# A change to a kernel

A Trainium2 kernel in Tile. Each change is traced through the code before it is run; then its result is given, and at the end why.

## The inputs

From the reference program:

~~~python
D_MODEL = 1024
BATCH = 1
SEQ = 512
DEPTH = 2
CHUNK = 64
N_MIXERS = 2
HEAD_SIZE = 64
N_HEADS = D_MODEL // HEAD_SIZE
D_FF = 4 * D_MODEL
CONV_WIDTH = 3
D_DECAY_LORA = 64
D_AAA_LORA = 64
D_MV_LORA = 32
D_GATE_LORA = 160
N_CONV_LAYERS = (DEPTH + 1) // 2
N_RWKV_LAYERS = DEPTH // 2
N_VRES = max(N_RWKV_LAYERS - 1, 0)
N_MOD = 6
NORM_EPS = 1e-6
GN_EPS = 64e-5
kernel_name = "hybrid_shortconv_rwkv7_adaln_encoder"
_drawn_inputs = setup_inputs
def setup_inputs(seed: int = 0) -> dict:
    key = jax.random.key(seed)
    ks = iter(jax.random.split(key, 40))
    D = D_MODEL
    nrm = lambda shape, s: jax.random.normal(next(ks), shape, jnp.float32) * s
    uni = lambda shape, lo, hi: jax.random.uniform(next(ks), shape, jnp.float32, lo, hi)
    NC, NR, NV = N_CONV_LAYERS, N_RWKV_LAYERS, N_VRES
    return {
        "x": nrm((BATCH, SEQ, D), 1.0),
        "c": nrm((BATCH, D), 1.0),
        "norm_g": 1.0 + nrm((DEPTH, 2, D), 0.05),
        "final_g": 1.0 + nrm((D,), 0.05),
        "ada_w": nrm((DEPTH, D, N_MOD * D), 0.5 * D ** -0.5),
        "ada_b": nrm((DEPTH, N_MOD * D), 0.02),
        "conv_w_in": nrm((NC, D, 3 * D), D ** -0.5),
        "conv_w": nrm((NC, CONV_WIDTH, D), CONV_WIDTH ** -0.5),
        "conv_w_out": nrm((NC, D, D), D ** -0.5),
        "rw_mu": uni((NR, 6, D), 0.0, 1.0),
        "rw_w_rkv": nrm((NR, 3, D, D), D ** -0.5),
        "rw_w_o": nrm((NR, D, D), D ** -0.5),
        "rw_w0": uni((NR, D), -6.5, -1.5),
        "rw_w1": nrm((NR, D, D_DECAY_LORA), D ** -0.5),
        "rw_w2": nrm((NR, D_DECAY_LORA, D), 0.1 * D_DECAY_LORA ** -0.5),
        "rw_a0": nrm((NR, D), 0.1),
        "rw_a1": nrm((NR, D, D_AAA_LORA), D ** -0.5),
        "rw_a2": nrm((NR, D_AAA_LORA, D), 0.1 * D_AAA_LORA ** -0.5),
        "rw_g1": nrm((NR, D, D_GATE_LORA), D ** -0.5),
        "rw_g2": nrm((NR, D_GATE_LORA, D), D_GATE_LORA ** -0.5),
        "rw_k_k": 0.85 + nrm((NR, D), 0.05),
        "rw_k_a": 1.0 + nrm((NR, D), 0.05),
        "rw_r_k": nrm((NR, N_HEADS, HEAD_SIZE), 0.1),
        "rw_ln_w": 1.0 + nrm((NR, D), 0.05),
        "rw_ln_b": nrm((NR, D), 0.02),
        "rw_v0": 1.0 + nrm((NV, D), 0.1),
        "rw_v1": nrm((NV, D, D_MV_LORA), D ** -0.5),
        "rw_v2": nrm((NV, D_MV_LORA, D), 0.1 * D_MV_LORA ** -0.5),
        "mlp_w1": nrm((DEPTH, D, D_FF), D ** -0.5),
        "mlp_w2": nrm((DEPTH, D_FF, D), D_FF ** -0.5),
    }
def setup_inputs(seed=0):
    import zlib
    import numpy as np
    out = dict(_drawn_inputs(seed))
    spreads = {}
    factors = {'rw_w1': 8.0,
     'rw_w2': 8.0,
     'rw_a0': 8.0,
     'rw_a1': 8.0,
     'rw_a2': 8.0,
     'rw_k_k': 3.521,
     'rw_k_a': 3.091,
     'rw_ln_w': 8.0,
     'rw_ln_b': 29.266}
    for name, (base, spread) in spreads.items():
        noise = np.random.default_rng([zlib.crc32(name.encode()), seed]).standard_normal(out[name].shape)
        drawn = base * np.exp(spread * noise) if base else spread * noise
        out[name] = __import__('jax').numpy.asarray(drawn.astype(out[name].dtype))
    for name, factor in factors.items():
        out[name] = (out[name] * factor).astype(out[name].dtype)
    return out
~~~

## The kernel

This version passes the check below. Parts that the changes do not touch are left out, as marked.

~~~python
import math
from contextlib import ExitStack
from itertools import islice
import concourse.bass as bass
import concourse.tile as tile
from concourse import mybir
from concourse.masks import make_identity
from concourse._compat import with_exitstack
F32 = mybir.dt.float32
F32R = mybir.dt.float32r
AF = mybir.ActivationFunctionType
ALU = mybir.AluOpType
PSUM = bass.MemoryType.PSUM
DRAM = bass.MemoryType.DRAM
P = 128
D = 1024
T = 512
KB = D // P
NFF = 4
C0 = math.exp(-0.5)
NBIG, NTMP, NRAW, NCV = 34, 9, 2, 3
NPRE, NLAST, NFIRST, KCHAIN = 7, 3, 3, 2
NWARM = 3
MANUAL = {mybir.EngineType.PE}
RORDER = (4, 5, 6, 7, 0, 1, 2, 3)
MSTEP, SIDE = (6.75, 6.5, 5.75, 2.75), (1.5, 1.0, 2.6, 2.2)
FILLS = 1.463, 1.0
POSTW = 0.742
STATY = 0.155
BENG = None
PLAN = "TfffffnWWsKlWsfcWKscfWscKWscfnWscsUWcscLLXcBLLXXLLXXLLXXaGAX"
# ... lines 32 to 37 stand in the diff
GLD = 0
ORDERS = ('a b2 b v k l w z y i I4 I w c d', 'i a4 b3 a3 v2 a3 a v3 k I v b3 w1 b c1 l2 w e l3 y l z d2 d c', 'a1 i a6 o9 a2 a b1 o2 k I1 o b2 I b w1 v w z1 l e z2 c1 z y d c', 'i a2 o9 a4 o1 o1 a I1 k I1 I1 o1 w3 o v1 I3 I w1 w c1 b1 b2 v3 v y3 b c6 z5 y z3 c2 l3 l d z3 z e c', 'o')
NORM_EPS = 1e-6
GN_EPS = 64e-5
VEC = {n: i for i, n in enumerate(
    ["ng00", "ng01", "ng10", "ng11", "fg"]
    + [f"ab{l}{v}" for l in range(2) for v in range(6)]
    + ["cw0", "cw1", "cw2"] + [f"mu{i}" for i in range(6)]
    + ["w0", "a0", "kk", "ka", "rk", "lnw", "lnb"])}
NVEC = len(VEC)
@with_exitstack
def trunk(ctx: ExitStack, tc: tile.TileContext, x_in, vec_in, c_in, ada0, ada, cin_a, wmain,
          l1_in, g1_in, l2_in, g2_in, out, stop=None):
    nc = tc.nc
    V, A, G, PE = nc.vector, nc.scalar, nc.gpsimd, nc.tensor
    ENGS = dict(A=None, V=V, G=G)
    const = ctx.enter_context(tc.tile_pool(name="const", bufs=1))
    ps = ctx.enter_context(tc.tile_pool(name="ps", bufs=8, space=PSUM))
    dram = ctx.enter_context(tc.tile_pool(name="dram", bufs=1, space=DRAM))
# ... lines 57 to 61 left out
    def bank(shape=(P, T)):
        return ps.tile(list(shape), F32, tag="ps", name=f"ps{uid()}")
    def sm(shape, bufs=2):
        return const.tile(list(shape), F32, tag="s" + "_".join(map(str, shape)), name=f"sm{uid()}", bufs=bufs)
    def big(shape=(P, 2, T), dt=F32R):
# ... lines 67 to 69 left out
    def tmp(dt=F32):
        return pool.tile([P, T], dt, tag="t", name=f"t{uid()}", bufs=NTMP)
    def pair():
        t = big()
        return t[:, 0], t[:, 1]
    def blocks():
        t = [big(dt=F32) for _ in range(KB // 2)]
        return [t[k // 2][:, k % 2] for k in range(KB)]
    x = blocks()
    vec = const.tile([P, NVEC * KB], F32, name="vec")
    cj = pool.tile([P, 2, D], F32, tag="x2", name="cj", bufs=1)
    cb, junk = cj[:, 0], cj[:, 1]
    cr, cs = (big((P, D), F32) for _ in range(2))
    nc.sync.dma_start(cr, c_in.broadcast_to([P, D]))
    nc.sync.dma_start(vec, vec_in)
    for k in range(KB):
        nc.sync.dma_start(x[k], x_in[:, k * T:(k + 1) * T])
    def vv(n, k=None):
        o = VEC[n] * KB
        return vec[:, o:o + KB] if k is None else vec[:, o + k:o + k + 1]
    ident = const.tile([P, P], F32, name="ident")
    make_identity(nc, ident)
    ones = const.tile([P, P], F32, name="ones")
    G.memset(ones, 1.0)
    cmask = const.tile([P, T], F32, name="cmask")
    G.memset(cmask, 1.0)
    G.memset(cmask.rearrange("p (c t) -> p c t", t=64)[:, :, 0:1], 0.0)
    epsn = const.tile([P, 1], F32, name="epsn")
    G.memset(epsn, NORM_EPS)
    epsg = const.tile([P, 1], F32, name="epsg")
    G.memset(epsg, GN_EPS)
# ... lines 101 to 103 left out
    wst = dict(raw={}, cv={}, nraw=0, ncv=0, pos=0, behind=None)
    NW = wmain.shape[0]
    def split(dst_hi, dst_lo, src, eng=None):
        A.copy(dst_hi, src)
        return (eng or V).tensor_tensor(dst_lo, src, dst_hi.bitcast(F32), op=ALU.subtract)
    def raw(src, shape=(P, KB, P)):
        t = pool.tile(list(shape), F32, tag="raw", name=f"raw{uid()}", bufs=NRAW)
        ins = nc.sync.dma_start(t, src)
        if wst["behind"] is not None:
            behind(ins, wst["behind"])
        return t
    def w_raw(upto):
        while wst["nraw"] < min(upto, NW):
            i = wst["nraw"]
            wst["raw"][i] = raw(wmain[i].rearrange("p (k m) -> p k m", m=P))
            wst["nraw"] += 1
    def w_conv(upto, spare=False, eng=None):
        while wst["ncv"] < min(upto, NW):
            i = wst["ncv"]
            w_raw(i + 1)
            hi, lo = ((big if spare else wtile)((P, KB, P)) for _ in range(2))
            wst["last"] = split(hi, lo, wst["raw"].pop(i), G if spare else eng)
            wst["cv"][i] = (hi, lo)
            wst["ncv"] += 1
    def w_take(n):
        i = wst["pos"]
        wst["pos"] += n
        w_conv(i + n)
        return [wst["cv"].pop(i + q) for q in range(n)]
    def w_ahead():
        w_conv(wst["pos"] + NCV - 1)
        w_raw(wst["pos"] + NCV - 1 + NRAW - 1)
    FULL = slice(0, T)
    HALVES = [slice(0, T // 2), slice(T // 2, T)]
    def passes(dst, whi, wlo, ahi, alo, start, stop):
        PE.matmul(dst, whi, ahi, start=start, stop=False)
        PE.matmul(dst, whi, alo, start=False, stop=False)
        return PE.matmul(dst, wlo, ahi, start=False, stop=stop)
    def linear(n, acts, norm=None, more=0, each=lambda k, sl: None):
        ws = w_take(n)
        pt = [bank() for _ in range(n + more)]
        for sl in HALVES if norm else (FULL,):
            if more and sl.start:
                w_conv(wst["pos"] + more, eng=G)
                ws += w_take(more)
            for k in range(KB):
                if norm and sl.start:
                    norm.block(k, sl)
                each(k, sl)
                hi, lo = acts[k]
                for i in range(n):
                    passes(pt[i][:, sl], ws[i][0][:, k, :], ws[i][1][:, k, :], hi[:, sl], lo[:, sl],
                           k == 0, k == KB - 1)
                for i in range(n, len(ws)):
                    passes(pt[i], ws[i][0][:, k, :], ws[i][1][:, k, :], hi, lo, k == 0, k == KB - 1)
                if norm and sl.start == 0 and k == KCHAIN:
                    norm.chain(HALVES[1])
        w_ahead()
        return pt
    mods = {(l, v): const.tile([P, KB], F32, name=f"mod{l}{v}") for l in range(2) for v in range(6)}
    ada_units = [(l, v, m) for l in range(2) for v in ((2, 3, 4, 5) if l == 0 else range(6)) for m in range(KB)]
    ast = dict(raw={}, n=0, d=0)
    def ada_dot(l, v, m, w):
        return V.tensor_tensor_reduce(junk, w, cb, 1.0, vv(f"ab{l}{v}", m), ALU.mult, ALU.add, mods[l, v][:, m:m + 1])
    def ada_pump(n):
        for _ in range(n):
            if ast["n"] >= len(ada_units):
                return
            while ast["d"] < min(len(ada_units), ast["n"] + 2):
# ... lines 173 to 181 left out
    add = [None]
    def add_sq(acc, k, sl):
        if k == 0:
            A.activation(acc[:, sl], x[k][:, sl], AF.Square)
        else:
            w = sl.stop - sl.start
            t = tmp()
            A.activation(t[:, :w], x[k][:, sl], AF.Square)
            add[0] = V.tensor_tensor(acc[:, sl], acc[:, sl], t[:, :w], op=ALU.add)
    def new_acc():
        return tmp()
    def rstd_bcast(acc, sl):
        n = (sl.stop - sl.start) // P
        pt = bank((P, n))
        for i in range(n):
            o = sl.start + i * P
            PE.matmul(pt[:, i:i + 1], acc[:, o:o + P], ones[:, 0:1], start=True, stop=True)
        sd = sm((P, 4))
        A.activation(sd[:, :n], pt, AF.Sqrt, scale=1.0 / D, bias=epsn)
        V.reciprocal(sd[:, :n], sd[:, :n])
        dg = tmp().rearrange("p (n m) -> p n m", m=P)
        V.tensor_tensor(dg[:, :n, :], ident.unsqueeze(1).broadcast_to([P, n, P]),
                        sd[:, :n].unsqueeze(2).broadcast_to([P, n, P]), op=ALU.mult)
        pb = bank((P, n * P))
        PE.matmul(pb, ones, dg[:, :n, :], start=True, stop=True)
        return pb
    def h_block(k, sl, pb, g, sh, hi, lo=None):
        w = sl.stop - sl.start
        t = tmp()
        V.scalar_tensor_tensor(t[:, :w], x[k][:, sl], g[:, k:k + 1], pb, op0=ALU.mult, op1=ALU.mult)
        A.activation(hi[:, sl], t[:, :w], AF.Identity, bias=sh[:, k:k + 1])
        return lambda: V.scalar_tensor_tensor(lo[:, sl], t[:, :w], sh[:, k:k + 1], hi[:, sl].bitcast(F32),
                                              op0=ALU.add, op1=ALU.subtract)
    class Norm:
        def __init__(self, l, s, acc, split_h=True):
            self.l, self.s, self.acc, self.split_h, self.h, self.pb = l, s, acc, split_h, None, {}
        def chain(self, sl):
            l, s = self.l, self.s
            if self.h is None:
                self.g = const.tile([P, KB], F32, name=f"gs{l}{s}")
                V.scalar_tensor_tensor(self.g, mods[l, 3 * s + 1], 1.0, vv(f"ng{l}{s}"), op0=ALU.add, op1=ALU.mult)
                self.h = [pair() for _ in range(KB)] if self.split_h else blocks()
            self.pb[sl.start] = rstd_bcast(self.acc, sl)
        def start(self, k, sl):
            hl = self.h[k] if self.split_h else (self.h[k],)
            return h_block(k, sl, self.pb[sl.start], self.g, mods[self.l, 3 * self.s], *hl)
        def block(self, k, sl):
            rest = self.start(0, sl) if k == 0 else self.rest
            if k + 1 < KB:
                self.rest = self.start(k + 1, sl)
            rest()
    class FinalNorm:
        def __init__(self, acc):
            self.acc = acc
        def chain(self, sl):
            self.pb = rstd_bcast(self.acc, sl)
        def block(self, k, sl):
            w = sl.stop - sl.start
            t = tmp()
            V.scalar_tensor_tensor(t[:, :w], x[k][:, sl], vv("fg", k), self.pb, op0=ALU.mult, op1=ALU.mult)
            nc.sync.dma_start(out[:, k * T + sl.start:k * T + sl.stop], t[:, :w])
    def dump():
        for k in range(KB):
            nc.sync.dma_start(out[:, k * T:(k + 1) * T], x[k])
    def residual(pt, m, sl, gt):
        V.scalar_tensor_tensor(x[m][:, sl], pt[:, sl], gt[:, m:m + 1], x[m][:, sl], op0=ALU.mult, op1=ALU.add)
    def out_linear(acts, gt, nxt, side=lambda: None):
        n = NLAST
        for m in range(KB - n):
            pt = linear(1, acts)[0]
            residual(pt, m, FULL, gt)
            add_sq(nxt.acc, m, FULL)
            side()
        ws = w_take(n)
        def mm(pt, i, sl):
            for k in range(KB):
                passes(pt[:, sl], ws[i][0][:, k, :], ws[i][1][:, k, :], acts[k][0][:, sl], acts[k][1][:, sl],
                       k == 0, k == KB - 1)
        last_tiles(mm, gt, nxt)
    def last_tiles(mm, gt, nxt, spare=NFIRST):
        n = NLAST
        pt = [bank() for _ in range(n)]
        for sl in HALVES:
            for i in range(n):
                mm(pt[i], i, sl)
                if sl.start == 0 and i < spare:
                    w_conv(wst["pos"] + i + 1, True)
                residual(pt[i], KB - n + i, sl, gt)
                add_sq(nxt.acc, KB - n + i, sl)
                if sl.start:
                    for k in range(KB * i // n, KB * (i + 1) // n):
                        nxt.block(k, HALVES[0])
# ... lines 274 to 286 stand in the diff
                    hid.append(pair())
                    split(*hid[-1], r)
                    side()
            if q < NFF - 1:
                for m in range(KB):
                    residual(linear(1, hid)[0], m, FULL, gt)
                    side()
            else:
                nxt = mknext(new_acc())
                out_linear(hid, gt, nxt, side)
        return nxt
    warm = bank()
    def keep_warm(n, after=None):
        for _ in range(n):
            m = PE.matmul(warm, ones, cmask, start=True, stop=True)
            if after is not None:
                behind(m, after)
    arw = {}
    def ada_load(k):
        arw[k] = [big((P, D), F32) for _ in range(2)]
        for i in (1, 0):
            first = nc.sync.dma_start(arw[k][i], ada0[k, i])
        return first
    def weights(k):
# ... lines 311 to 313 left out
        A.copy(w[0], wr)
        return w, lambda: V.tensor_tensor(w[1], wr, w[0].bitcast(F32), op=ALU.subtract)
    g0 = const.tile([P, KB], F32, name="gs00")
    ada_load(0)
    with tc.manual_schedule(engines={mybir.EngineType.PE, mybir.EngineType.DVE, mybir.EngineType.Activation}):
        A.activation(cs, cr, AF.Sigmoid)
        V.tensor_tensor(cb, cr, cs, op=ALU.mult)
        keep_warm(NWARM)
        acc = new_acc()
        for k in range(KB):
            add_sq(acc, k, FULL)
            if k in (3, 5):
                keep_warm(2, add[0])
        A.activation(sm((P, 1)), epsn, AF.Sqrt)
        pm = bank((P, 4))
        for b in range(4):
            PE.matmul(pm[:, b:b + 1], acc[:, b * P:(b + 1) * P], ones[:, 0:1], start=True, stop=True)
        ada_dot(0, 1, 0, arw[0][1])
        keep_warm(1)
        sd = sm((P, 4))
        A.activation(sd, pm, AF.Sqrt, scale=1.0 / D, bias=epsn)
        V.reciprocal(sd, sd)
        pb = bank()
        dg = tmp()
        for b in range(4):
            c = slice(b * P, (b + 1) * P)
            V.tensor_scalar(dg[:, c], ident, sd[:, b:b + 1], None, op0=ALU.mult)
            PE.matmul(pb[:, c], ones, dg[:, c], start=True, stop=True)
# ... lines 342 to 344 left out
        pts = [bank() for _ in range(NPRE)]
        for k in range(KB):
            ada_dot(0, 0, k, arw[k][0])
            V.scalar_tensor_tensor(g0[:, k:k + 1], mods[0, 1][:, k:k + 1], 1.0, vv("ng00", k), op0=ALU.add,
                                   op1=ALU.mult)
            h.append(pair())
            lo = h_block(k, FULL, pb, g0, mods[0, 0], *h[k])
# ... lines 352 to 354 left out
            if k + 1 < KB:
                first = ada_load(k + 1)
                ada_dot(0, 1, k + 1, arw[k + 1][1])
            lo()
# ... lines 359 to 361 left out
            for a, b in ((whi, 0), (wlo, 0), (whi, 1)):
                for i in range(NPRE):
                    PE.matmul(pts[i], a[:, i * P:(i + 1) * P], h[k][b], start=k == 0 and a is whi and not b,
                              stop=k == KB - 1 and b == 1)
    wst["behind"] = first
    w_ahead()
    wst["behind"] = None
    ada_pump(1)
    ob = []
    for j in range(KB):
        pc, pv, pg = [pts[3 * j + i] if 3 * j + i < NPRE else linear(1, h)[0] for i in range(3)]
        cs = tmp()
        A.copy(cs, pc)
        u = tmp()
        V.tensor_tensor(u, cs, pv, op=ALU.mult)
        t = tmp()
        A.activation(t, u, AF.Identity, scale=vv("cw2", j))
        V.scalar_tensor_tensor(t[:, 1:], u[:, :T - 1], vv("cw1", j), t[:, 1:], op0=ALU.mult, op1=ALU.add)
        V.scalar_tensor_tensor(t[:, 2:], u[:, :T - 2], vv("cw0", j), t[:, 2:], op0=ALU.mult, op1=ALU.add)
        V.tensor_tensor(t, t, pg, op=ALU.mult)
        ob.append(pair())
        split(*ob[j], t)
        ada_pump(3)
    ada_until(0, 4)
    n01 = Norm(0, 1, new_acc())
    out_linear(ob, mods[0, 2], n01)
    if stop == "conv":
        return dump()
    blk = const.tile([P, P], F32, name="blk")
    G.memset(blk, 0.0)
    G.memset(blk[0:64, 0:64], 1.0)
    G.memset(blk[64:, 64:], 1.0)
    blkr = const.tile([P, P], F32R, name="blkr")
    V.tensor_copy(blkr, blk)
    sum2 = const.tile([64, 96], F32, name="sum2")
    for r in range(0, 64, 32):
        V.tensor_copy(sum2[r:r + 32].rearrange("p (m c) -> p m c", c=32),
                      ident[r:r + 32, r:r + 32].unsqueeze(1).broadcast_to([32, 3, 32]))
    cen = const.tile([P, P], F32, name="cen")
    V.scalar_tensor_tensor(cen, blk, -1.0 / 64, ident, op0=ALU.mult, op1=ALU.add)
    mk = const.tile([P, 2, P], F32, name="mk")
    G.memset(mk, 1.0)
    for i, op in ((0, ALU.is_gt), (1, ALU.is_ge)):
        G.affine_select(out=mk[:, i], in_=mk[:, i], pattern=[[1, P]], compare_op=op, fill=0.0, base=0,
                        channel_multiplier=-1)
    mask = const.tile([P, 2, 64], F32, name="mask")
    V.tensor_copy(mask[0:64], mk[0:64, :, 0:64])
    V.tensor_copy(mask[64:], mk[64:, :, 64:])
    omu = const.tile([P, 6, KB], F32, name="omu")
    V.tensor_scalar(omu.rearrange("p n k -> p (n k)"), vec[:, VEC["mu0"] * KB:(VEC["mu5"] + 1) * KB], -1.0, 1.0,
                    op0=ALU.mult, op1=ALU.add)
    half1 = const.tile([P, 1], F32, name="half1")
    G.memset(half1, 0.5)
    half = const.tile([P, 4, KB], F32, name="half")
    hka, oka, hw0, ha0 = (half[:, i] for i in range(4))
    for dst, n, f, o in ((hka, "ka", 0.5, 0.0), (oka, "ka", -0.5, 1.0), (hw0, "w0", 0.5, 0.0), (ha0, "a0", 0.5, 0.0)):
        V.tensor_scalar(dst, vv(n), f, o, op0=ALU.mult, op1=ALU.add)
    h = []
    def mix(n, k, sl, hi=None, lo=None, eng=None, split_now=True, eng_u=None):
        w = sl.stop - sl.start
        o = int(sl.start == 0)
        t = tmp()
        if eng_u is not None:
            eng_u.tensor_scalar(t[:, :w], h[k][:, sl], omu[:, n, k:k + 1], 0.0, op0=ALU.mult, op1=ALU.add)
        else:
            A.activation(t[:, :w], h[k][:, sl], AF.Identity, scale=omu[:, n, k:k + 1])
        def rest():
            V.scalar_tensor_tensor(t[:, o:w], h[k][:, sl.start + o - 1:sl.stop - 1], vv(f"mu{n}", k), t[:, o:w],
                                   op0=ALU.mult, op1=ALU.add)
            if hi is None:
                return t
            split(hi[:, sl], lo[:, sl], t[:, :w], eng)
        return rest() if split_now else rest
    class Mixed(Norm):
        def __init__(self, acc):
            super().__init__(1, 0, acc, split_h=False)
            self.xk = []
        def start(self, k, sl):
            if not self.xk:
                h[:] = self.h
                self.xk.extend(pair() for _ in range(KB))
            super().start(k, sl)
            return mix(2, k, sl, *self.xk[k], eng=G, split_now=False, eng_u=(V, None)[k % 2])
# ... lines 445 to 450 left out
    def by_row(dst, src, f, w):
        G.tensor_tensor(dst, src, f.unsqueeze(2).broadcast_to([P, KB, w]), op=ALU.mult)
# ... lines 453 to 476 left out
    def second_split(n):
        hi, lo = big((P, D)), big((P, D))
# ... lines 479 to 492 left out
    NCH = T // 64
# ... lines 494 to 505 left out
        (V.tensor_copy if KEYC[j] == "V" else A.copy)(kb[j][:, 0], pt)
        sq = ar[j][:, 0] if j in ar else kb[j][:, 1]
        A.activation(sq, pt, AF.Square, scale=vv("kk", j))
# ... lines 509 to 521 left out
    def inv_norms(j0, j1, after=None):
# ... lines 523 to 535 left out
    def beside(k, sl):
        mixed_products(lora, lw["wa0"][:, k], lw["wa1"][:, k], sl, k == 0, k == KB - 1, k)
    pts = linear(NFIRST, n10.xk, n10, NMORE, beside)
    for pt in pts:
        key(pt)
    gs = dram.tile([P, KB, T], F32, name="gs")
    sp = dram.tile([KB // 2, 2, P, 2 * T], F32, name="sp")
    with tc.manual_schedule(engines=MANUAL):
# ... lines 544 to 587 left out
        def scaled():
# ... lines 589 to 603 left out
            pb = bank()
# ... lines 605 to 618 left out
        def chunk_back(lag):
# ... lines 620 to 622 left out
            if not Xs:
                Xs.append(pool.tile([P, 2, 32, 32], F32, tag="x2", name="xs2", bufs=1))
# ... lines 625 to 751 left out
        He, Arb, BK, SV, pY, TI, Z = {}, {}, {}, {}, {}, {}, {}
        ob = [None] * KB
        def held(ins):
            behind(ins, gate[0])
# ... lines 756 to 775 left out
        vt, bo, vdone, xv = {}, {}, set(), []
        def v_tile(j):
            w_conv(wst["pos"] + 1)
            (whi, wlo), = w_take(1)
            pt = bank()
            for k in range(KB):
                passes(pt, whi[:, k, :], wlo[:, k, :], *xv[k], k == 0, k == KB - 1)
                yield 0.65
            w_ahead()
            if j % 2 == 0:
                t = big(dt=F32)
                vt[j], vt[j + 1] = t[:, 0], t[:, 1]
            held(A.copy(vt[j], pt))
            vdone.add(j)
        def values(g, p):
            j = 2 * g + p
            while j not in vdone:
                c = next(side)
                assert c >= 0
                yield c
            turned(j, 2, vt[j])
            yield 0.9
        def bonus(g, p):
            j = 2 * g + p
            pbn = bank()
            hi, lo = tmp(F32R), tmp(F32R)
            split(hi, lo, bo.pop(j), BENG)
            PE.matmul(pbn, blkr, hi, start=True, stop=False)
            PE.matmul(pbn, blkr, lo, start=False, stop=True)
            V.tensor_tensor(vt[j], vt[j], pbn, op=ALU.mult)
            yield 0.86
        def turned_blocks(g):
            t2 = TI[g] = big((P, 16, 64), F32)
            held(V.transpose(t2.rearrange("p u t -> p (u t)"), TT[g].rearrange("p u t -> p (u t)")))
            for o in (0, 64):
                G.memset(t2[o:o + 32, :, 32:], 0.0)
            yield 0
        def inverse_level(g):
            t2 = TI[g]
            pw = bank((P, 16, 32))
# ... lines 816 to 818 left out
            W1 = tmp().rearrange("p (u t) -> p u t", t=32)
            for o in (0, 64):
                A.copy(W1[o + 32:o + 64], pw[o + 32:o + 64])
            yield 1.0
            pt = bank((P, 16, 32))
# ... lines 824 to 826 left out
            for o in (0, 64):
                A.copy(t2[o + 32:o + 64, :, 0:32], pt[o + 32:o + 64])
            yield 1.0
        def corrected(g, p):
            z = Z.pop((g, p))
            if p == 0:
                Arb[g] = big((P, 2, NCH, 64), F32)
            for q in range(2):
                pz = bank((P, 4, 2, 64))
                cs = slice(4 * q, 4 * q + 4)
                for c in range(4):
# ... lines 838 to 840 left out
                    if c % 2:
                        yield 0.5
                for hh in range(2):
                    A.copy(BK[g, hh][rows_of(hh), p, cs], pz[rows_of(hh), :, 0])
                A.copy(Arb[g][:, p, cs], pz[:, :, 1])
        def turned(j, n, src):
            g, p = j // 2, j % 2
            pt = bank((P, 4, P))
# ... lines 849 to 853 left out
            for hh in range(2):
# ... lines 855 to 857 left out
                for par in range(2):
                    src = pt[rows_of(par), :, 64 * hh:64 * hh + 64]
                    held(A.copy(dst[:, :, par], src) if (hh ^ par) in TA[n] else V.tensor_copy(dst[:, :, par], src))
        def prestage(g, p):
# ... lines 862 to 864 left out
            bo[j] = tmp()
            V.scalar_tensor_tensor(bo[j], rt, vv("rk", j), kt, op0=ALU.mult, op1=ALU.mult)
            prb = bank((P, NCH, 64))
            for c in range(NCH):
# ... lines 869 to 871 left out
                if c % 4 == 3:
                    yield 0.85
            held(V.tensor_tensor(Z[g, p][:, :, 1], prb, mask[:, 1].unsqueeze(1).broadcast_to([P, NCH, 64]),
                                 op=ALU.mult))
            for q in range(2):
                pk = bank((P, 4, 2, 64))
                for c in range(4):
# ... lines 879 to 882 left out
                    if c % 2:
                        yield 0.67
                for hh in range(2):
                    o = rows_of(hh, True)
                    dst = H[hh][o].rearrange("p n (c t) -> p n c t", t=64)[:, :, 4 * q:4 * q + 4]
                    V.tensor_tensor(dst, pk[o].rearrange("p c n t -> p n c t"),
                                    mask[o].unsqueeze(2).broadcast_to([64, 2, 4, 64]), op=ALU.mult)
            kbv = kb[j].rearrange("p n (c t) -> p n c t", t=64)
            G.tensor_tensor(kbv, kbv, eend[g][:, p].unsqueeze(1).unsqueeze(3).broadcast_to([P, 2, NCH, 64]),
                            op=ALU.mult)
        def columns(g, p):
            j = 2 * g + p
            for n in range(2):
                turned(j, n, kb[j][:, 1 - n])
                yield 0.6
        outs_late, last_wc = [], [None]
        def step(g, c, ready):
            js = (2 * g, 2 * g + 1)
            H = lambda p, hh: He[js[p]] if hh == 0 else ar[js[p]]
            if c == 0:
                for p in range(2):
                    pY[js[p]] = bank()
            UV = pool.tile([P, 2, 2, 64], F32, tag="uv", name=f"uv{uid()}", bufs=3)
            for hh in range(2):
                o = rows_of(hh, True)
                A.copy(UV[o, hh], SV[g, hh][o, :, c])
            pt = bank((P, 2, 2, 64))
# ... lines 910 to 913 left out
            A.copy(UV[64:, 1], pt[64:, 0])
            if c == 0:
                gate[0] = wc
            for hh in range(2):
                if 0 < c < NCH - 1:
                    r = rows_of(hh)
                    G.tensor_tensor(SV[g, hh][r, :, c + 1], SV[g, hh][r, :, c],
                                    eend[g][r, :, c:c + 1].broadcast_to([64, 2, 64]), op=ALU.mult)
# ... lines 922 to 924 left out
            if outs_late:
                outs_late.pop(0)()
            yield
            if c < NCH - 1:
                for p in range(2):
                    for hh in range(2):
                        PE.matmul(pt[rows_of(hh), 1, p], BK[g, hh][:, p, c], UV[:, hh, p], start=True, stop=True)
                for hh in range(2):
                    r = rows_of(hh)
                    if c:
                        V.tensor_tensor(SV[g, hh][r, :, c + 1], SV[g, hh][r, :, c + 1], pt[r, 1], op=ALU.add)
                    else:
                        V.tensor_copy(SV[g, hh][r, :, c + 1], pt[r, 1])
            def outputs():
                for p in range(2):
                    for hh in range(2):
                        r = rows_of(hh)
                        PE.matmul(pY[js[p]][r, cuts[c]], SV[g, hh][:, p, c], H(p, hh)[:, 1, cuts[c]], start=True,
                                  stop=False)
                for p in range(2):
                    for hh in range(2):
                        r = rows_of(hh)
                        PE.matmul(pY[js[p]][r, cuts[c]], UV[r, hh, p], Arb[g][r, p, c], start=False, stop=True)
            outs_late.append(outputs)
# ... lines 949 to 1012 stand in the diff
        def weave(*gens):
            gens = list(gens)
            while gens:
                for gn in list(gens):
                    c = next(gn, None)
                    if c is None:
                        gens.remove(gn)
                    else:
                        yield c
        def order(g):
            parts = {"i": turned_blocks(g), "I": inverse_level(g)} if g < NG else {}
            if g > 1:
                parts["o"] = post(g - 2)
            for p in range(2 if g < NG else 0):
                parts["ab"[p]] = prestage(g, p)
                parts["vw"[p]] = values(g, p)
                parts["kl"[p]] = columns(g, p)
                parts["cd"[p]] = corrected(g, p)
                parts["yz"[p]] = bonus(g, p)
            def loads():
                if 2 <= g + 1 < NG:
                    gate[0] = last_wc[0]
                    even(g + 1)
                yield 0
            parts["e"] = loads()
            for e in ORDERS[g].split():
                if e[0] in parts:
                    yield from (islice(parts[e[0]], int(e[1:])) if e[1:] else parts[e[0]])
                elif e[0] == "w":
                    yield 0.6
        class Fill:
            def __init__(self, *gens):
                self.gens, self.left = list(gens), [0.0] * len(gens)
            def __call__(self, *budgets):
                for i, b in enumerate(budgets):
                    self.left[i] += b
                while True:
                    i = max(range(len(budgets)), key=lambda i: self.left[i] if self.gens[i] else -1e9)
                    if self.left[i] <= 0 or self.gens[i] is None:
                        return
                    c = next(self.gens[i], None)
                    if c is None:
                        self.gens[i] = None
                    elif c < 0:
                        self.left[i] = min(self.left[i], 0.0)
                    else:
                        self.left[i] -= c
        NG = KB // 2
        def x_back():
            xy = pool.tile([P, 2, 2, T], F32, tag="x2", name="xy", bufs=1)
            t = [xy[:, 0], xy[:, 1], big(dt=F32), big(dt=F32)]
            x[:] = [t[k // 2][:, k % 2] for k in range(KB)]
            for k in range(KB):
                held(nc.sync.dma_start(x[k], xs[:, k]))
            yield XWAIT
        nr, sub0 = KB - done["R"], subst[0]
        def beside_tile(i, mixes):
            while len(xv) < mixes:
                xv.append(pair())
                mix(3, len(xv) - 1, FULL, *xv[-1])
            if steps:
# ... lines 1074 to 1080 stand in the diff
                spill()
            gates()
            if j < 2:
                He[j] = big(dt=F32)
                nc.sync.dma_start(He[j][0:64], ar[j][0:64])
            beside_tile(i, KB * (i + 1) // nr)
        inverted()
        for i in range(NVEARLY):
            while len(vdone) <= i:
                next(side)
            beside_tile(nr + i, KB)
        assert not steps
        begin(0)
        Fill(order(0))(1e9)
        fill = Fill(None, side)
# ... lines 1096 to 1117 stand in the diff
    if stop == "mlp1":
        return dump()
_INS = ["x", "vec", "c", "ada0", "ada", "cin_a", "wmain", "l1", "g1", "l2", "g2"]
def _layout(inp):
    import numpy as np
    f = lambda n: np.asarray(inp[n])
    d = {}
    d["x"] = f("x")[0].T.reshape(KB, P, T).transpose(1, 0, 2).reshape(P, KB * T)
    d["c"] = f("c")
    vs = {"ng00": f("norm_g")[0, 0], "ng01": f("norm_g")[0, 1], "ng10": f("norm_g")[1, 0],
          "ng11": f("norm_g")[1, 1], "fg": f("final_g"),
          "w0": f("rw_w0")[0], "a0": f("rw_a0")[0], "kk": f("rw_k_k")[0], "ka": f("rw_k_a")[0],
          "rk": f("rw_r_k")[0].reshape(-1), "lnw": f("rw_ln_w")[0], "lnb": f("rw_ln_b")[0]}
    for l in range(2):
        for v in range(6):
            vs[f"ab{l}{v}"] = f("ada_b")[l, v * D:(v + 1) * D]
    for i in range(3):
        vs[f"cw{i}"] = f("conv_w")[0, i]
    for i in range(6):
        vs[f"mu{i}"] = f("rw_mu")[0, i]
    d["vec"] = np.concatenate([vs[n].reshape(KB, P).T for n in VEC], axis=1)
# ... lines 1139 to 1148 left out
    tiles = order[NPRE:]
    tiles += list(cols(f("conv_w_out")[0]))
    def mlp(l):
        up = cols(f("mlp_w1")[l])
        r = []
        for q in range(NFF):
            r += list(up[q * KB:(q + 1) * KB])
            r += list(cols(f("mlp_w2")[l, q * D:(q + 1) * D]))
        return r
    tiles += mlp(0)
    for i in (1, 0, 2):
        w = cols(f("rw_w_rkv")[0, i])
        tiles += [w[j] for j in (RORDER if i == 0 else range(KB))]
    tiles += list(f("rw_w_o")[0].reshape(KB, P, D))
    tiles += mlp(1)
    d["wmain"] = np.stack(tiles)
# ... lines 1165 to 1171 left out
def kernel(**inputs):
# ... lines 1173 to 1177 left out
    for n, a in _layout(inputs).items():
        arrays[f"in_{n}"] = a
        args.append(nc.dram_tensor(f"in_{n}", a.shape, mybir.dt.from_np(a.dtype), kind="ExternalInput").ap())
    args.append(nc.dram_tensor("out_0", (P, KB * T), F32, kind="ExternalOutput").ap())
# ... lines 1182 to 1185 left out
    return _np.ascontiguousarray(o.reshape(P, KB, T).transpose(2, 1, 0).reshape(1, T, D))
~~~

## The check

Each version is built for the chip and then run in the instruction-level simulator with its race detector on. The run must end, and the outputs must be finite and agree with the reference within bounds. A version can fail by a data race, a semaphore race, a deadlock, NaN or inf, wrong values, a read of memory that it has not written, or a refusal by the build. The simulator fills memory that was never written with NaN and refuses most reads of bytes that still belong to an earlier tile. Tile gives a tile its slot at its first write; tiles of one tag take their slots in the order in which the code first writes them, while other ready work may be reordered; a deadlock over slots is found when the kernel is built. The race detector takes semaphore waits and drains, with what follows from them, as order. Queue order serves between TensorE's matmuls and transposes, except in the row-tile case below; on another engine it does not order a compute instruction's write after an earlier compute instruction's read, whatever the distance. It also counts as data races, when nothing orders them, two engines on one PSUM bank and 32-partition quadrant, reads included; two matmuls from different row tiles of one tiling mode into one bank and quadrant; and two Pool instructions in which different Q7 cores both read or both write the same 16 partitions, the cores being counted from each operand's start partition. A wait on an engine's compute instruction covers its earlier compute instructions. Most reads of SBUF or PSUM bytes last written under another tensor's name are refused, padding included.

## Change 1, to the kernel above

~~~diff
--- before.py
+++ after.py
@@ -32,6 +32,7 @@
 NVEARLY, NSUB, USUB = 2, 7, 0.06
 G2ENG = None
 NMORE = 2
+NEARLY, NBESIDE = (3, 5), 3
 TA = (0, 1), (0, 1), (0, 1)
 XWAIT = 10.067
 KEYC = 'VAAAVAAA'
@@ -274,13 +275,13 @@
             if sl.start == 0:
                 w_ahead()
                 nxt.chain(sl)
-    def mlp(l, norm, mknext, side=lambda: None):
+    def mlp(l, norm, mknext, side=lambda: None, tiles=()):
         gt = mods[l, 5]
         for q in range(NFF):
             hid = []
             while len(hid) < KB:
                 first = q == 0 and not hid
-                for pt in linear(NFIRST if first else 1, norm.h, norm if first else None):
+                for pt in first and tiles or linear(NFIRST if first else 1, norm.h, norm if first else None):
                     r = tmp()
                     A.activation(r, pt, AF.Relu)
                     V.tensor_tensor(r, r, r, op=ALU.mult)
@@ -949,64 +950,98 @@
             if c == NCH - 1:
                 outs_late.pop(0)()
             yield
-        def post(g):
-            pv = bank((P, 4, 2, 2))
-            sqs, gts = [], []
+        normed, stepped, gts_of = set(), set(), {}
+        def post(g, sl=FULL):
+            while sl.stop < T and (g, sl.stop) not in stepped:
+                yield -1
+            first, w = sl.start == 0, sl.stop - sl.start
+            nb = w // P
+            pv = bank((P, nb, 2, 2))
+            sqs = []
+            if first:
+                gts_of[g] = [tmp() for _ in range(2)]
+                for p in range(2):
+                    held(nc.sync.dma_start(gts_of[g][p], gs[:, 2 * g + p]))
+            gts = gts_of[g]
             for p in range(2):
-                gts.append(tmp())
-                held(nc.sync.dma_start(gts[p], gs[:, 2 * g + p]))
                 sqs.append(tmp())
-                A.activation(sqs[p], pY[2 * g + p], AF.Square, scale=0.125)
+                A.activation(sqs[p][:, :w], pY[2 * g + p][:, sl], AF.Square, scale=0.125)
             for p in range(2):
                 j = 2 * g + p
                 yw = tmp()
-                A.activation(yw, pY[j], AF.Identity, scale=vv("lnw", j))
-                V.scalar_tensor_tensor(vt[j], vt[j], vv("lnb", j), gts[p], op0=ALU.add, op1=ALU.mult)
-                G.tensor_tensor(gts[p], gts[p], yw, op=ALU.mult)
+                A.activation(yw[:, :w], pY[j][:, sl], AF.Identity, scale=vv("lnw", j))
+                if first:
+                    V.scalar_tensor_tensor(vt[j], vt[j], vv("lnb", j), gts[p], op0=ALU.add, op1=ALU.mult)
+                G.tensor_tensor(gts[p][:, sl], gts[p][:, sl], yw[:, :w], op=ALU.mult)
             yield 0
             for p in range(2):
-                for b in range(4):
+                for b in range(nb):
                     PE.matmul(pv[:, b, p], sqs[p][:, b * P:(b + 1) * P], blk[:, 0:P:64], start=True, stop=True)
                     yield STATY
-            sd = const.tile([P, 2, 4, 2], F32, name=f"sd{g}")
+            sd = const.tile([P, 2, 4, 2], F32, name=f"sd{g}{sl.start}")
             for p in range(2):
-                A.activation(sd[:, p], pv[:, :, p], AF.Sqrt, bias=epsg)
-                V.reciprocal(sd[:, p], sd[:, p])
-                A.copy(sqs[p].rearrange("p (b h m) -> p b h m", b=4, h=2),
-                       sd[:, p].unsqueeze(3).broadcast_to([P, 4, 2, 64]))
-            yield POSTW
+                A.activation(sd[:, p, :nb], pv[:, :, p], AF.Sqrt, bias=epsg)
+                V.reciprocal(sd[:, p, :nb], sd[:, p, :nb])
+                A.copy(sqs[p][:, :w].rearrange("p (b h m) -> p b h m", b=nb, h=2),
+                       sd[:, p, :nb].unsqueeze(3).broadcast_to([P, nb, 2, 64]))
+            yield POSTW * nb / 4
             for p in range(2):
                 j = 2 * g + p
                 pb = bank()
-                for b in range(4):
+                for b in range(nb):
                     PE.transpose(out=pb[:, b * P:(b + 1) * P], in_=sqs[p][:, b * P:(b + 1) * P], identity=ident)
-                V.tensor_tensor(gts[p], gts[p], pb, op=ALU.mult)
-                V.tensor_tensor(gts[p], gts[p], vt[j], op=ALU.add)
-                ob[j] = pair()
-                split(*ob[j], gts[p])
-                yield 0.6
+                V.tensor_tensor(gts[p][:, sl], gts[p][:, sl], pb[:, :w], op=ALU.mult)
+                V.tensor_tensor(gts[p][:, sl], gts[p][:, sl], vt[j][:, sl], op=ALU.add)
+                if first:
+                    ob[j] = pair()
+                split(ob[j][0][:, sl], ob[j][1][:, sl], gts[p][:, sl])
+                normed.add((j, sl.stop))
+                yield 0.6 * nb / 4
         WENG = None, None, G
-        def o_part(g, nxt=None):
-            while ob[2 * g + 1] is None:
+        def o_product(ws, g, pt, m, sl):
+            for i in range(2):
+                hi, lo = ob[2 * g + i]
+                passes(pt[:, sl], ws[i][0][:, m], ws[i][1][:, m], hi[:, sl], lo[:, sl], i == 0, i == 1)
+        def o_part(g):
+            while (2 * g + 1, T) not in normed:
                 yield -1
             ws = w_take(2)
-            gt = mods[1, 2]
-            def mm(pt, m, sl):
-                for i in range(2):
-                    hi, lo = ob[2 * g + i]
-                    passes(pt[:, sl], ws[i][0][:, m], ws[i][1][:, m], hi[:, sl], lo[:, sl], i == 0, i == 1)
-            fin = nxt is not None
-            for m in range(KB - NLAST * fin):
+            for m in range(KB):
                 pt = bank()
-                mm(pt, m, FULL)
-                residual(pt, m, FULL, gt)
-                if fin:
-                    add_sq(nxt.acc, m, FULL)
+                o_product(ws, g, pt, m, FULL)
+                residual(pt, m, FULL, mods[1, 2])
                 yield 1.3
-            if fin:
-                last_tiles(lambda pt, i, sl: mm(pt, KB - NLAST + i, sl), gt, nxt)
-            else:
-                w_conv(wst["pos"] + 2, eng=WENG[g])
+            w_conv(wst["pos"] + 2, eng=WENG[g])
+        n11, wlast, wfirst, early = Norm(1, 1, new_acc()), [], [], []
+        def o_half(sl, beside=None):
+            while (2 * NG - 1, sl.stop) not in normed:
+                yield -1
+            if not wlast:
+                wlast.extend(w_take(2))
+                w_conv(wst["pos"] + NEARLY[1], True)
+            for m in range(KB):
+                pt = bank()
+                o_product(wlast, NG - 1, pt, m, sl)
+                residual(pt, m, sl, mods[1, 2])
+                add_sq(n11.acc, m, sl)
+                yield 0.75
+                if beside is not None:
+                    next(beside, None)
+        def mlp_half(n, sl, blocks):
+            while len(early) < n[1]:
+                early.append(bank())
+                wfirst.extend(w_take(1))
+            for k in range(KB):
+                if blocks:
+                    n11.block(k, sl)
+                hi, lo = n11.h[k]
+                for i in range(*n):
+                    passes(early[i][:, sl], wfirst[i][0][:, k, :], wfirst[i][1][:, k, :], hi[:, sl], lo[:, sl],
+                           k == 0, k == KB - 1)
+                yield 0.36 * (n[1] - n[0])
+        def chained(sl):
+            n11.chain(sl)
+            yield 0.5
         def chain(*gens):
             for gn in gens:
                 yield from gn
@@ -1074,7 +1109,8 @@
                 advance(sub0 + (1 - sub0) * (i + 1) / NSUB)
                 if not steps:
                     nc.sync.dma_start(sc2.rearrange("q p s t -> p q s t"), Xs[0])
-        side = chain(*(v_tile(j) for j in range(KB)), x_back(), o_part(0), o_part(1), o_part(2))
+        side = chain(*(v_tile(j) for j in range(KB)), x_back(), o_part(0), o_part(1), o_part(2),
+                     o_half(HALVES[0]), chained(HALVES[0]), mlp_half((0, NEARLY[0]), HALVES[0], True))
         for i in range(nr):
             j = r_tile()
             while done["p"] < min(done["R"], KB // 2):
@@ -1096,22 +1132,33 @@
         for g in range(NG):
             cost = 16.6 * (g + 1 < NG) + (3.0 + POSTW) * (g > 0)
             fill.gens[0], fill.left[0] = order(g + 1), 0.0
+            if g + 1 == NG:
+                fill.gens[0] = chain(fill.gens[0], post(g, HALVES[0]))
             def ready():
                 if g + 1 < NG:
                     begin(g + 1)
             f, r = cost / MSTEP[g] / 2.5, SIDE[g] / 2.5
             for c in range(NCH):
                 for i, b in enumerate(step(g, c, ready)):
+                    if c == NCH // 2 and not outs_late:
+                        stepped.add((g, T // 2))
                     b = FILLS[i]
                     fill(f * b, r * b)
             fill(1e9, 0.0)
-        Fill(post(NG - 1), side)(1e9, 1e9)
-    n11 = Norm(1, 1, new_acc())
-    for _ in o_part(NG - 1, n11):
-        pass
+        Fill(post(NG - 1, HALVES[1]), side)(1e9, 1e9)
+        w_ahead()
+        late_tiles = mlp_half((NEARLY[0], NEARLY[1]), HALVES[0], False)
+        for _ in o_half(HALVES[1], islice(late_tiles, NBESIDE)):
+            pass
+        n11.chain(HALVES[1])
+        for _ in late_tiles:
+            pass
+        for _ in mlp_half((0, NEARLY[1]), HALVES[1], True):
+            pass
+        w_ahead()
     if stop == "rwkv":
         return dump()
-    fin = mlp(1, n11, lambda acc: FinalNorm(acc))
+    fin = mlp(1, n11, lambda acc: FinalNorm(acc), tiles=early)
     fin.chain(HALVES[1])
     for k in range(KB):
         fin.block(k, HALVES[1])
~~~

### Trace

1. Hunks in order.
 - A new constant, `NEARLY, NBESIDE = (3, 5), 3`.
 - `mlp` gains `tiles`, which can replace the first `linear` call.
 - `post(g, sl)` works on a column range. It touches the `pY` banks, the "t" tiles `gts`, `sqs` and `yw`, const `sd`, and the `ob` pairs.
 - `o_part` loses its final form. `o_half`, `mlp_half` and `chained` appear, with PSUM list `early`, weight lists `wlast` and `wfirst`, and `n11` made earlier.
 - `side` gains three generators.
 - The last group's loop appends `post(g, HALVES[0])` and sets `stepped`; the tail is rewritten and `mlp(1, ...)` receives `early`.

2. Could `post(3, HALVES[0])` read `pY` columns not yet written? Its gate is `while sl.stop < T and (g, sl.stop) not in stepped: yield -1`, with key (3, 256).
 - Step c=0 appends `outputs`. Each later step pops the earlier one before its first `yield`.
 - At c=4 the pop issues the outputs of c=3, so the list is empty at the first yield and `stepped.add((g, T // 2))` runs. Before that, only c=0..3 were issued.
 - The definition of `cuts` is left out. At 64 columns a chunk, these four fill columns 0..255, which is what the activations read.
 The second yield of c=4 finds one entry, but the key is already set.

3. ACT now reads `pY[j][:, sl]` while PE still writes columns 256..511 of the same bank. The Trainium skill's PSUM page makes any two engines on one bank and quadrant a collision, whatever the columns. Both accesses name the same tile `pY[j]`, and Tile serialises same-bank pairs of two engines within one tensor. PE's later writes wait for the ACT read, so no unordered pair arises. A later `start=True` clears the bank's has_written bits, but c=0..3 have each finished with `stop=True`, and data is not cleared.

4. Do the halves of `post` combine properly?
 - First half: `gts` is loaded whole. `vt = (vt + lnb) * gts` runs over all 512 columns, and only then does `gts[:, 0:256]` take `yw`.
 - Second half: `gts[:, 256:512]` is still the raw gate and `vt` is final, so the product and sum match the old ones.
 - Shapes: w=256, nb=2. `pv` is [P,2,2,2]; `pv[:, :, p]` is [P,2,2] against `sd[:, p, :2]`. `sqs[:, :256]` viewed with b=2, h=2, m=64 fits, and `pb[:, :w]` covers just the two transposes.
 - `sd` names are sd00, sd10, sd20, sd30 and sd3256, all distinct.
 For g<3 with FULL every expression is the old one. `bonus` for `vt[6]` and `vt[7]` comes from `order(3)`, drained by `fill(1e9, 0.0)` of the previous group.

5. Can the generators stall on `-1`?
 - In group 3, `order(4)` is `post(2)`, then `post(3, H0)`. At c<4 a `-1` sets that budget to 0 and the loop goes on.
 - After c=7, `fill(1e9, 0.0)` finds the key set and drains the chain, so (6,256) and (7,256) are in `normed`.
 - The new `Fill(post(3, H1), side)(1e9, 1e9)` has no `-1` left: `o_part(2)` needs (5,512), `o_half(H0)` needs (7,256), and H1's stop is T. Both are exhausted.
 - `o_half(HALVES[1], ...)` needs (7,512), added by that `post`, so its loop never takes the `-1` yield.

6. PSUM slots: eight, with PE in manual order.
 - During group 3 the budgets are f = 3.742/2.75/2.5 = 0.544 and r = 0.88, about 1.34 and 2.17 a step. `post(2)` costs 3.2 and `o_part(2)` 10.4, so `o_half(H0)` starts near the end of the steps or later.
 - Final Fill: two `pY`, `pv`, a post `pb`, one `o_half` bank. `post` H1 costs about 1.6 and `o_half` 6.0, so `post` is over before `chained`.
 - Then `n11.pb` plus `early[0..2]` is four.
 - Tail: `early` five plus one rotating bank; then the `chain(H1)` pair makes seven at most.
 - In `mlp`, five `early` plus `n11.pb` leave two for `linear(1)`, and the reads that release `early` come first.
 Every release depends on earlier code, so PE order forms no cycle here.

7. SBUF slots of the "big" tag, 34.
 - `o_half` writes 5 weights x 2 = 10 spares after `ob[6]` and `ob[7]`. The printed steps write no later big tile of group 3.
 - `n11.h` adds 8 pairs, one slot each, first written after `post` H1 by the budget count.
 - At that point: x 2, `vt` 1, `ob` 2, spares 10, h 8, about 23 plus group 3 remnants whose readers are already issued.
 - In `mlp`, `hid` adds 8.
 The sizes of some group tiles are left out, but nothing in these counts needs a later PE instruction to free a slot.

8. The "t" tag, 9 slots. `n11.acc` takes its slot at its first write, the Square at k=0 of `o_half(H0)`, and lives to `chain(H1)`. Alongside it: `gts` 2, `sqs` 2, `yw` up to 2, one `add_sq` temporary; that is 8. `yw` is freed by a G multiply and `t` by a V add, neither behind a later PE instruction. By the time `chained` writes `dg`, `post` H1 is finished in code. `held` ties the loads to an earlier VectorE instruction through `gate[0]`.

9. Weight order.
 - `w_take(2)` fetches the w_o blocks of group 3, converted by `o_part(2)`. `w_conv(pos + 5, True)` converts the first five mlp(1) up tiles.
 - `mlp_half((0,3))` takes three; `mlp_half((3,5))` starts with `len(early) == 3` and takes two; the third call takes none.
 - `w_ahead()` with pos at 3 of 5: conversions to pos+2 already exist, and one raw is fetched. The last `w_ahead` converts tiles 5 and 6, matching the next `linear(1)`.
 `wlast` stays in its wtile slots through H1. No wtile is requested meanwhile, since the five are `big`.

10. `mlp` with `tiles`: `first and tiles or linear(...)` gives five banks for l=1 and falls through to `linear` for the empty tuple. `hid` reaches 5, then three single `linear` calls reach 8. All of `early` is complete: `mlp_half((0,3), H0)`, `((3,5), H0)`, then `((0,5), H1)`.
 Is any accumulation open twice in one bank? `late_tiles` is drained before the H1 call, so H0 groups are closed when H1's `start` clears bits. `islice(late_tiles, 3)` consumes k=0..2 and the rest resumes at k=3.

11. `Norm.block`: H0 runs k=0..7 inside `mlp_half((0,3))`, after `chained`; the (3,5) call passes `blocks=False` and rereads the finished H0 of `h`. H1 runs after `n11.chain(HALVES[1])`, by which time `o_half(H1)` has updated all eight x tiles. `rstd_bcast` on H0 reads only `acc[:, 0:256]`, complete after `o_half(H0)`.
 `mods[1,3]` and `mods[1,4]` are needed earlier than before. Their `ada_dot` uses `cj`, tag "x2" with one slot, which `xs2` and `xy` take over before any `o_part`; the pump calls themselves are partly left out, but that slot could not pass on while dots remained.

12. Operand legality: G touches only `gts`, `yw` and weight tiles in SBUF; PSUM reads stay on ACT and VectorE, one PSUM tensor per instruction. Matmul outputs are 256 columns within one bank.

13. Weighing: no fault is found. The riskiest new access is ACT's half read of `pY` during PE's remaining steps, closed by the `stepped` gate and same-tile bank ordering. The residual doubt is a slot deadlock in parts left out. The forecast is a pass.

Verdict before the run: it passes the check (chance of passing: 82 in 100).

### Result

The version passed the check.

## Why change 1 passed

A near version deadlocked:

~~~text
DeadlockException: Deadlock detected!
Tile w1364_8815 (needed by I-8817, InstTensorCopy from kernel.py::108) is waiting for a slot of tag 'w' of pool 'pool' (bufs=6); all of that tag's slots are held by w1308_8566, w1309_8567, w1311_8572, w1312_8573, w1361_8809, w1362_8810.
Tile raw1398_9123 (needed by I-9124, InstDMACopy from kernel.py::112) is waiting for a slot of tag 'raw' of pool 'pool' (bufs=2); all of that tag's slots are held by raw1363_8813, raw1366_8819.
If the tiles on a line above must be live at the same time, raise bufs= for their tag or give some of them another tag.
  line 1229, in kernel: with tile.TileContext(nc) as tc:
~~~

From that version to this one:

~~~diff
--- before.py
+++ after.py
@@ -1019,5 +1019,5 @@
             if not wlast:
                 wlast.extend(w_take(2))
-                w_conv(wst["pos"] + NEARLY[0], True)
+                w_conv(wst["pos"] + NEARLY[1], True)
             for m in range(KB):
                 pt = bank()
~~~

The change was easiest to break at the weight slots of the last output projection. `o_half` takes two pairs with `wlast.extend(w_take(2))`. These fill four of the six slots of tag 'w' and are read until `o_half(HALVES[1], ...)` ends.

Before that, the tail calls `w_ahead()`, which runs `w_conv(wst["pos"] + NCV - 1)`. After `mlp_half((0, NEARLY[0]), ...)` has taken three tiles, that asks for MLP tiles 3 and 4. Here `w_conv(wst["pos"] + NEARLY[1], True)` has already put all five into `big` tiles, so the call converts nothing and only fetches one raw tile.

The near version converted three. Tiles 3 and 4 then needed four 'w' slots beside the four held. The message fits: two earlier pairs and w1361, w1362 hold all six slots, and w1364 waits. `islice(late_tiles, NBESIDE)` sets matmuls on tile 4 between those of `o_half`, in manual PE order. The later `wlast` reads that would free slots stand behind a matmul waiting for tile 4. The raw1398 line likely follows, since raw1363 fits the source of the blocked split.

The rule, six slots and no release before the last reader, comes from the message and the printed code. The near version gives no program for a chip.

The trace in hindsight. The forecast was right. Step 9 decided it: "No wtile is requested meanwhile, since the five are `big`", with conversions to `pos+2` already present at three of five taken. The near run confirms that this line is what keeps the build free of a cycle. Step 13 instead names the half read of `pY` as the riskiest access. That access is also sound under the simulator.



Steps 2, 7, 8 and 11 rest partly on left-out lines: `cuts`, the sizes of some group tiles, the engine of the instruction `wc` that `gate[0]` holds, and the pump calls. The pass settles the doubt over a slot deadlock in the left-out parts for this build. Chip behaviour was not run.

To carry over. When a change keeps weights live across a longer stretch and prefetches others beside it, add the held pairs to every conversion that later calls, `w_ahead()` included, request before the last read. Compare that sum with the tag's slots, and see whether a matmul in fixed order waits in between.
